# A change to a kernel

A Trainium2 kernel in Tile. Each change is traced through the code before it is run; then its result is given, and at the end why.

## The inputs

From the reference program:

~~~python
D_MODEL = 1024
BATCH = 1
SEQ = 512
DEPTH = 2
N_MIXERS = 2
N_SSD_LAYERS = (DEPTH + N_MIXERS - 1) // N_MIXERS
N_LRU_LAYERS = DEPTH // N_MIXERS
SSD_EXPAND = 2
SSD_D_INNER = SSD_EXPAND * D_MODEL
SSD_HEADDIM = 64
SSD_HEADS = SSD_D_INNER // SSD_HEADDIM
SSD_GROUPS = 4
SSD_HPG = SSD_HEADS // SSD_GROUPS
SSD_D_STATE = 128
SSD_CONV = 4
SSD_CHUNK = 128
SSD_CONV_DIM = SSD_D_INNER + 2 * SSD_GROUPS * SSD_D_STATE
SSD_IN_DIM = SSD_D_INNER + SSD_CONV_DIM + SSD_HEADS
LRU_WIDTH = 1280
LRU_HEADS = 10
LRU_BLOCK = LRU_WIDTH // LRU_HEADS
LRU_CONV = 4
LRU_C = 8.0
D_FF = 4 * D_MODEL
FFN_CONV = 3
EPS = 1e-6
N_EVEN = (DEPTH + 1) // 2
N_ODD = DEPTH // 2
HGRN_DIM = D_MODEL // 2
HGRN_HEAD_DIM = 128
HGRN_HEADS = HGRN_DIM // HGRN_HEAD_DIM
HGRN_CHUNK = 64
S5_DIM = D_MODEL - HGRN_DIM
S5_GROUP = 16
S5_GROUPS = S5_DIM // S5_GROUP
S5_STATE = 64
S5_DT_MIN = 1e-3
S5_DT_MAX = 1e-1
EVEN_IN = 4 * HGRN_DIM + S5_DIM
MLA_HEADS = 8
MLA_Q_RANK = 384
MLA_KV_RANK = 256
def setup_inputs(seed=0):
    out = dict(first_inputs(seed))
    for name, value in second_inputs(seed + 1).items():
        if name != "x":
            out[name + "_2"] = value
    return out
def setup_inputs(seed=0):
    import zlib
    import numpy as np
    out = dict(_drawn_inputs(seed))
    spreads = {}
    factors = {'ssd_conv_b': 3.292,
     'lru_b_gx': 8.0,
     'lru_b_ga': 8.0,
     'lru_b_out': 3.267,
     'ffn_conv_b': 3.815,
     'norm_mix_g_2': 6.161,
     'norm_ffn_g_2': 5.36,
     'final_norm_g_2': 8.309,
     'hgrn_lb_logits_2': 3.295,
     'hgrn_norm_g_2': 8.0,
     's5_a_re_2': 64.0,
     's5_a_im_2': 64.0,
     's5_log_dt_2': 64.0,
     's5_b_re_2': 64.0,
     's5_b_im_2': 64.0,
     's5_c_re_2': 64.0,
     's5_c_im_2': 64.0,
     's5_b_glu_2': 46.584,
     'mla_q_norm_g_2': 8.0,
     'mla_kv_norm_g_2': 8.0,
     'ffn_conv_b_2': 7.817}
    for name, (base, spread) in spreads.items():
        noise = np.random.default_rng([zlib.crc32(name.encode()), seed]).standard_normal(out[name].shape)
        drawn = base * np.exp(spread * noise) if base else spread * noise
        out[name] = __import__('jax').numpy.asarray(drawn.astype(out[name].dtype))
    for name, factor in factors.items():
        out[name] = (out[name] * factor).astype(out[name].dtype)
    return out
~~~

## The kernel

This version passes the check below. Parts that the changes do not touch are left out, as marked.

~~~python
import numpy as np
import concourse.bass as bass
import concourse.tile as tile
from concourse import mybir
from concourse.masks import make_identity
F32 = mybir.dt.float32
F32R = mybir.dt.float32r
I32 = mybir.dt.int32
AF = mybir.ActivationFunctionType
ALU = mybir.AluOpType
AX = mybir.AxisListType
PSUM = bass.MemoryType.PSUM
DRAM = bass.MemoryType.DRAM
P = 128
T = 512
KD = 8
EPS = 1e-6
FF1 = 32
FF2 = 22
def _cols(v):
    return np.ascontiguousarray(v.reshape(-1, P).T)
def _blocks(w):
    k, m = w.shape
    return w.reshape(k // P, P, m // P, P).transpose(0, 2, 1, 3)
def _pad_cols(w, m):
    return np.concatenate([w, np.zeros((w.shape[0], m - w.shape[1]), w.dtype)], 1)
def _chunks(w, order, per):
    b = _blocks(w)
    ks = np.array([k for k, _ in order])
    js = np.array([j for _, j in order])
    g = b[ks, js]
    n = len(order) // per
    return np.ascontiguousarray(
        g.reshape(n, per, P, P).transpose(0, 2, 1, 3).reshape(n, P, per * P))
def _up(w, js):
    kt = w.shape[0] // P
    return _chunks(w, [(k, j) for j in js for k in range(kt)], kt)
def _down(w, groups):
    return _chunks(w, [(k, j) for ks in groups for j in range(w.shape[1] // P) for k in ks], 8)
def _by_channel(n):
    return np.arange(n).reshape(-1, 8, 16).transpose(0, 2, 1).reshape(-1)
def _groups(*sizes):
    out, k = [], 0
    for n in sizes:
        out.append(tuple(range(k, k + n)))
        k += n
    return out
G_SSD = _groups(4, 4, 4, 2, 2)
G_LRU = _groups(4, 4, 2)
G_EVEN = [(4, 5, 6, 7), (0, 1), (2, 3)]
G_MLA = _groups(4, 2, 2)
G_FF = {FF1: _groups(*(4,) * 7, 2, 2), FF2: _groups(*(4,) * 5, 2)}
N_CHUNKS = (41 + 16) + (20 + 3 + 10) + 2 * 96 + 2 * 66 + (20 + 2 + 8) + (6 + 4 + 6 + 8)
class Vec:
    def __init__(self):
        self.at, self.parts, self.n = {}, [], 0
    def add(self, name, a):
        self.at[name] = (self.n, a.shape[1])
        self.parts.append(a)
        self.n += a.shape[1]
def layout(i):
    out, v = {}, Vec()
    def bc(a):
        return np.broadcast_to(a.reshape(1, -1), (P, a.size))
    for l in range(2):
# ... lines 66 to 96 left out
    def two(a, b):
        return np.concatenate([a, b], 0)
# ... lines 99 to 108 left out
    out["freq"] = np.ascontiguousarray(np.tile(f.astype(np.float32), 4).reshape(P, 1))
    return out, v.at
def weights(i, used):
# ... lines 112 to 126 left out
    parts.update(lin=lin, lg=lg, lout=_down(i["lru_w_out"][0], G_LRU))
    bc = _by_channel(512)
    w = i["even_w_in_2"][0]
    w = np.concatenate([w[:, :2048], w[:, 2048 + bc]], 1)
    kj = [(k, j) for j in range(16, 20) for k in range(KD)]
    kj += [(k, j) for k in range(KD) for j in range(8, 12)]
    for h in range(4):
        kj += [(k, j) for j in (4 + h, h, 12 + h) for k in range(KD)]
    wo = i["even_w_out_2"][0]
    wo = np.concatenate([wo[:512], wo[512 + bc]], 0)
    parts.update(ein=_chunks(w, kj, 8), glu=_down(i["s5_w_glu_2"][0][bc][:, bc], _groups(4)),
                 eout=_down(wo, G_EVEN))
    w = i["odd_w_in_2"][0]
# ... lines 140 to 161 left out
class Pool:
    def __init__(self, pool, allocs):
        self.pool, self.allocs = pool, allocs
    def tile(self, shape, dt, name, tag=None, bufs=None):
        kw = {k: v for k, v in (("tag", tag), ("bufs", bufs)) if v is not None}
        t = self.pool.tile(shape, dt, name=name, **kw)
        if tag is not None:
            self.allocs.setdefault((id(self), tag), []).append(t.tensor.name)
        return t
class Chunk:
    def __init__(self, halves):
        self.halves = halves
    def blk(self, n):
        hi, lo = self.halves[n // 4]
        s = slice((n % 4) * P, (n % 4) * P + P)
        return hi[:, s], lo[:, s]
class Weights:
    def __init__(self, c, ap):
        self.c, self.ap, self.n = c, ap, ap.shape[0]
        self.used, self.count, self.halves, self.raw = [], {}, [], None
        self.look, self.plan, self.done = 2, ("av",), 0
    def load(self):
        c, i = self.c, self.done // 2
        m = min(2, self.n - i)
        self.raw = c.wraw.tile([P, 2, 1024], F32, name="raw", tag="raw")
        if i:
            c.nc.sync.dma_start(self.raw[:, :m], self.ap[i:i + m].rearrange("j p f -> p j f"))
    def load_half(self, h):
        s = slice((h % 2) * T, (h % 2) * T + T)
        self.c.nc.sync.dma_start(self.raw[:, h // 2, s], self.ap[h // 2][:, s])
    def _half(self):
# ... lines 193 to 197 left out
        hi = c.wsp.tile([P, T], F32R, name="wh", tag="wh")
        lo = c.wsp.tile([P, T], F32R, name="wl", tag="wl")
# ... lines 200 to 207 left out
    def ahead(self, n):
        while self.done < min(n, 2 * self.n):
            self._half()
    def next(self, name):
        i = len(self.used)
        self.used.append((name, self.count.get(name, 0)))
        self.count[name] = self.count.get(name, 0) + 1
        self.ahead(2 * i + 2 + self.look)
        return Chunk(self.halves[2 * i:2 * i + 2])
class Flow:
    def __init__(self):
        self.t, self.q, self.n = 0.0, [], 0
    def spawn(self, gen, prio, delay=0.0, cond=None):
        self.q.append([prio, self.n, gen, self.t + delay, cond])
        self.n += 1
    def run(self):
        while self.q:
            ok = [e for e in self.q if e[4] is None or e[4]()]
            now = [e for e in ok if e[3] <= self.t]
            if not now:
                self.t = min(e[3] for e in ok)
                continue
            e = min(now, key=lambda v: (v[0], v[1]))
            try:
                r = next(e[2])
            except StopIteration:
                self.q.remove(e)
                continue
            self.t += r[0]
            e[3] = self.t + r[1]
            e[4] = r[2] if len(r) > 2 else None
def build(tc, nc, aps, at, stages):
# ... lines 240 to 243 left out
    with ExitStack() as st:
        def pool(name, bufs=1, space=None, **kw):
            if space is not None:
                kw["space"] = space
            return Pool(st.enter_context(tc.tile_pool(name=name, bufs=bufs, **kw)), c.allocs)
# ... lines 249 to 256 left out
        V, A, G, PE = nc.vector, nc.scalar, nc.gpsimd, nc.tensor
        W = Weights(c, aps["w"])
        nv = aps["vec"].shape[1]
        vec = const.tile([P, nv], F32, name="vec")
        x = [main.tile([P, T], F32, name=f"x{k}") for k in range(KD)]
# ... lines 262 to 271 left out
        def vc(name, j=0, n=1):
            o, m = at[name]
            assert j + n <= m
            return vec[:, o + j:o + j + n]
        ones = const.tile([P, P], F32, name="ones")
        G.memset(ones, 1.0)
        ident = const.tile([P, P], F32, name="ident")
        make_identity(nc, ident)
        epsb = const.tile([P, 1], F32, name="epsb")
        G.memset(epsb, EPS)
        eps4 = const.tile([P, 1], F32, name="eps4")
        G.memset(eps4, 4 * EPS)
        FINE = True
        HALF = (slice(0, 256), slice(256, 512))
        FULL = slice(0, T)
        def tmp(name, w=T, dt=F32):
            return wk.tile([P, w], dt, name=name, tag="t")
        def mmps(tag="mm"):
            if tag == "mm":
                return mmpool.tile([P, T], F32, name=tag, tag=tag)
            return c.ps.tile([P, T], F32, name=tag, tag=tag, bufs=c.psb[tag])
        def tt(o, a, b, op=ALU.mult, eng=None):
            (eng or V).tensor_tensor(o, a, b, op=op)
        def mm3(ps, w, xx, first, last):
            (wh, wl), (xh, xl) = w, xx
            PE.matmul(ps, lhsT=wh, rhs=xh, start=first, stop=False)
            PE.matmul(ps, lhsT=wh, rhs=xl, start=False, stop=False)
            PE.matmul(ps, lhsT=wl, rhs=xh, start=False, stop=last)
        def cut(xx, sl):
            return xx[0][:, sl], xx[1][:, sl]
        def proj(ps, ch, xs, k0=0):
            n = len(xs)
            for k in range(n):
                mm3(ps, ch.blk(k0 + k), xs[k], k == 0, k == n - 1)
        def split_to(hi, lo, src, eng=None):
            A.copy(hi, src)
            tt(lo, src, hi.bitcast(F32), ALU.subtract, eng=eng)
            return hi, lo
        def split(pl, src, name, bufs=1, eng=None):
            return split_to(pl.tile([P, T], F32R, name=name + "h", tag=name + "h", bufs=bufs),
                            pl.tile([P, T], F32R, name=name + "l", tag=name + "l", bufs=bufs), src, eng)
        def split_in(src, k):
            return split_to(main.tile([P, T], F32R, name=f"xh{k}", tag=f"xh{k}"),
                            main.tile([P, T], F32R, name=f"xl{k}", tag=f"xl{k}"), src)
        def add_square(s, t, k, sl=FULL, eng=None):
            if k == 0:
                A.activation(s[:, sl], t[:, sl], AF.Square)
            else:
                q = tmp("sq")
                A.activation(q[:, sl], t[:, sl], AF.Square)
                tt(s[:, sl], s[:, sl], q[:, sl], ALU.add, eng=eng)
        def log_exp():
            tc.keep_in_program_order(A.preload_act_table_set("natural_log_exp_and_others"))
        def inv_rms(r, s, n, sl=FULL, eps=None, load=True, fine=False):
            if load:
                log_exp()
            ps = mmps("ax")
            PE.matmul(ps[:, sl], lhsT=ones, rhs=s[:, sl], start=True, stop=True)
            A.activation(r[:, sl], ps[:, sl], AF.Ln, scale=1.0 / n, bias=epsb if eps is None else eps)
            A.activation(r[:, sl], r[:, sl], AF.Exp, scale=-0.5)
# ... lines 332 to 337 left out
        def new_s():
            return rpool.tile([P, T], F32, name="S", tag="S")
        def new_r():
            return rpool.tile([P, T], F32, name="R", tag="R")
        def rstd(tiles, n, eps=None, eng=None, r=None):
            s, r = new_s(), new_r() if r is None else r
            for k, t in enumerate(tiles):
                add_square(s, t, k, eng=eng)
            inv_rms(r, s, n, eps=eps, fine=FINE)
            return r
        class Entry:
            def __init__(self, gain):
                self.gain, self.xs, self.s, self.r = gain, [None] * KD, new_s(), None
                self.squared = False
            def put(self, k, sl=FULL, square=True):
                gk = vc(self.gain, k)
                if self.xs[k] is None:
                    self.xs[k] = (main.tile([P, T], F32R, name=f"xh{k}", tag=f"xh{k}"),
                                  main.tile([P, T], F32R, name=f"xl{k}", tag=f"xl{k}"))
                hi, lo = self.xs[k]
                self.last = A.activation(hi[:, sl], x[k][:, sl], AF.Identity, scale=gk)
                V.scalar_tensor_tensor(lo[:, sl], x[k][:, sl], gk, hi[:, sl].bitcast(F32),
                                       op0=ALU.mult, op1=ALU.subtract)
                if square:
                    add_square(self.s, x[k], k, sl, eng=G)
                    self.squared = True
            def norm(self, load=True):
                if self.r is None:
                    if not self.squared:
                        with tc.issue_after(self.last.ins):
                            for k in range(KD):
                                add_square(self.s, x[k], k)
                    self.r = new_r()
                    inv_rms(self.r, self.s, KD * P, load=load, fine=FINE)
                return self.r
# ... lines 373 to 385 left out
        def copy_first(a, ps, j):
            A.copy(a, ps)
        def drain(gen):
            for _ in gen:
                pass
        def post_end(name, hs, acc, gpost, nxt, units, xo=None):
# ... lines 392 to 396 left out
            chs = [W.next(name) for _ in range(n)]
            s, r = new_s(), new_r()
            def dn(j, h):
                sl = HALF[h]
                ps = mmps(c.dn)
                for k in range(n):
                    mm3(ps[:, sl], chs[j // per].blk((j % per) * n + k), cut(hs[k], sl), k == 0, k == n - 1)
                tt(acc[j][:, sl], ps[:, sl], acc[j][:, sl], ALU.add)
                add_square(s, acc[j], j, sl)
            def newx(k, h):
                sl = HALF[h]
                t = tmp("nx")
                tt(t[:, sl], acc[k][:, sl], r[:, sl], eng=G)
                V.scalar_tensor_tensor(x[k][:, sl], t[:, sl], vc(gpost, k), (xo or x)[k][:, sl],
                                       op0=ALU.mult, op1=ALU.add)
                nxt.put(k, sl)
            for j in range(KD):
                dn(j, 0)
            for j in range(3):
                dn(j, 1)
            inv_rms(r, s, KD * P, HALF[0], load=False)
            for j in range(3, KD):
                dn(j, 1)
            for k in range(KD):
                newx(k, 0)
            uc = [W.next(u) for u in units]
            up = [mmps() for _ in units]
            for k in range(KD):
                for u, ps in zip(uc, up):
                    mm3(ps[:, HALF[0]], u.blk(k), cut(nxt.xs[k], HALF[0]), k == 0, k == KD - 1)
                if k == 1:
                    inv_rms(r, s, KD * P, HALF[1], load=False)
            for k in range(KD):
                newx(k, 1)
            for u, ps in zip(uc, up):
                for k in range(KD):
                    mm3(ps[:, HALF[1]], u.blk(k), cut(nxt.xs[k], HALF[1]), k == 0, k == KD - 1)
            W.look = 2
            return up
        def res_end(name, hs, nxt):
            n = len(hs)
            per = 8 // n
            for j in range(KD):
                if j % per == 0:
                    ch = W.next(name)
                ps = mmps(c.dn)
                proj(ps, ch, hs, k0=(j % per) * n)
                tt(x[j], ps, x[j], ALU.add)
                nxt.put(j)
            return []
        def final_end(name, hs):
# ... lines 448 to 454 left out
            def dn(j, h):
                sl = HALF[h]
                ps = mmps(c.dn)
                for k in range(n):
                    mm3(ps[:, sl], chs[j // per].blk((j % per) * n + k), cut(hs[k], sl), k == 0, k == n - 1)
                tt(x[j][:, sl], ps[:, sl], x[j][:, sl], ALU.add)
                add_square(s, x[j], j, sl)
            def outs(h):
                sl = HALF[h]
                for k in range(0, KD, 2):
                    o = tmp("o").rearrange("p (j t) -> p j t", j=2)
                    for j in range(2):
                        V.scalar_tensor_tensor(o[:, j], x[k + j][:, sl], vc("final", k + j), r[:, sl],
                                               op0=ALU.mult, op1=ALU.mult)
                    nc.sync.dma_start(aps["out"][:, k:k + 2, sl], o)
            for j in range(KD):
                dn(j, 0)
            for j in range(3):
                dn(j, 1)
            inv_rms(r, s, KD * P, HALF[0], load=False)
            for j in range(3, KD):
                dn(j, 1)
            outs(0)
            inv_rms(r, s, KD * P, HALF[1], load=False)
            outs(1)
        def conv(name, src, nt, w, b):
            o = tmp(name)
            A.activation(o, src[:, nt - 1:], AF.Identity, scale=w[nt - 1], bias=b)
            for j in range(nt - 1):
                V.scalar_tensor_tensor(o, src[:, j:j + T], w[j], o, op0=ALU.mult, op1=ALU.add)
            return o
        def padded(name, nt):
            t = tmp(name, nt - 1 + T)
            G.memset(t[:, :nt - 1], 0.0)
            return t
# ... lines 490 to 505 left out
        def warm_up():
            ps = mmps("ax")
            for _ in range(11):
                PE.matmul(ps[:, :P], lhsT=ones, rhs=ones, start=True, stop=True)
        def token_major(pl, r):
            pt = mmps("ax")
            for q in range(4):
                PE.transpose(pt[:, q * 32:q * 32 + 32], r[:32, q * P:q * P + P], ident[:32, :32])
            rt = pl.tile([P, 4], F32, name="rt")
            V.tensor_copy(rt, pt[:, :P].rearrange("p (q e) -> p q e", e=32)[:, :, 0])
            return rt
        def ssd(pl, ent, pre, fin):
            NT = 24
            acc = x
            xs = ent.xs
            kept = dram.tile([P, KD, T], F32, name="kept")
            warm_up()
            U = pl.tile([P, P], F32, name="U")
            G.affine_select(U, ones, pattern=[[1, P]], base=0, channel_multiplier=-1,
                            compare_op=ALU.is_ge, fill=0.0)
            Lf = pl.tile([P, P], F32, name="Lf")
            G.affine_select(Lf, ones, pattern=[[-1, P]], base=0, channel_multiplier=1,
                            compare_op=ALU.is_gt, fill=0.0)
            L = pl.tile([P, P], F32R, name="L")
            V.tensor_copy(L, Lf)
            cwh = pl.tile([P, 5 * NT], F32, name="cwh")
            V.tensor_scalar(cwh, vc("scw", 0, 5 * NT), 0.5, None, op0=ALU.mult)
            def sm(name, dt=F32, w=P):
                return pl.tile([P, w], dt, name=name)
            dt, da, dtdec, etot = sm("dt"), sm("da"), sm("dtdec"), sm("etot")
            dah, dal = sm("dah", F32R), sm("dal", F32R)
            ecsh = pl.tile([32, T], F32R, name="ecsh")
            ecsl = pl.tile([32, T], F32R, name="ecsl")
            flow = Flow()
            st_ = Ctx()
            st_.quads, st_.downs, st_.normed = 0, 0, 0
            R, sums = [None], {}
            def dts(dtT):
                pt = mmps("ax")
                for q in range(4):
                    PE.transpose(pt[:, q * 32:q * 32 + 32], dtT[:, q * P:q * P + P], ident[:32, :32])
                v = tmp("dtv", P)
                tt(v.rearrange("p (q h) -> p q h", q=4), pt[:, :P].rearrange("p (q h) -> p q h", q=4),
                   vc("dtb", 0, 32).unsqueeze(1).to_broadcast([P, 4, 32]), ALU.add)
                softplus(dt, v, P)
                ea = tmp("ea", 32)
                A.activation(ea, vc("alog", 0, 32), AF.Exp)
                V.scalar_tensor_tensor(da.rearrange("p (q h) -> p q h", q=4),
                                       dt.rearrange("p (q h) -> p q h", q=4), -1.0,
                                       ea.unsqueeze(1).to_broadcast([P, 4, 32]), op0=ALU.mult, op1=ALU.mult)
                V.tensor_copy(dah, da)
                tt(dal, da, dah.bitcast(F32), ALU.subtract)
                yield 0.5, 8.0
                pd = mmps("ax")
                PE.matmul(pd[:, :P], lhsT=Lf, rhs=da, start=True, stop=True)
                PE.matmul(pd[:, P:2 * P], lhsT=ones, rhs=da, start=True, stop=True)
                dec = tmp("dec", P)
                A.activation(dec, pd[:, :P], AF.Exp)
                tt(dtdec, dt, dec)
                A.activation(etot, pd[:, P:2 * P], AF.Exp)
                pc = mmps("ax")
                for q in range(4):
                    PE.matmul(pc[:32, q * P:q * P + P], lhsT=da[:, q * 32:q * 32 + 32], rhs=U,
                              start=True, stop=True)
                ecs = tmp("ecs")
                A.activation(ecs[:32], pc[:32], AF.Exp)
                A.copy(ecsh, ecs[:32])
                tt(ecsl, ecs[:32], ecsh.bitcast(F32), ALU.subtract)
                yield 1.3, 0.0
            def pad_in(ps):
                pad = padded("cp", 4)
                tt(pad[:, 3:], ps, R[0])
                return pad
            def conv_silu(pad, ch, name, bufs):
                w = [cwh[:, t * NT + ch:t * NT + ch + 1] for t in range(5)]
                o = conv("co", pad, 4, w[:4], w[4])
                th = tmp("th")
                A.activation(th, o, AF.Tanh)
                y = pl.tile([P, T], F32, name=name, tag=name, bufs=bufs)
                V.scalar_tensor_tensor(y, th, 1.0, o, op0=ALU.add, op1=ALU.mult)
                return y
            def b3(a, n, m):
                return a.unsqueeze(2).to_broadcast([P, n, m])
            def bcs(g, B, C, out):
# ... lines 590 to 592 left out
                Bt = pl.tile([P, T], F32, name="Bt", tag="Bt", bufs=2)
                A.copy(Bt, pb)
                pcb = mmps("ax")
                for q in range(4):
                    s = slice(q * P, q * P + P)
                    PE.matmul(pcb[:, s], lhsT=B[:, s], rhs=C[:, s], start=True, stop=True)
                cbm = pl.tile([P, T], F32, name="cbm", tag="cbm", bufs=2)
                tt(cbm.rearrange("p (q l) -> p q l", q=4), pcb.rearrange("p (q l) -> p q l", q=4),
                   U.unsqueeze(1).to_broadcast([P, 4, P]))
                selr = pl.tile([32, 8, 64], F32R, name="selr", tag="selr", bufs=2)
# ... lines 603 to 607 left out
            def core(g, qd, bc, xc, zs, gated):
                Bt, cbm, C, selr = bc
                xdt = pl.tile([P, 4, 256], F32, name="xdt", tag="xdt", bufs=2)
                xdd = tmp("xdd"), tmp("xdd")
                for q2 in range(2):
                    px = mmps("ax")
                    for q in range(2):
                        for j in range(2):
                            PE.transpose(px[:, (2 * q + j) * P:(2 * q + j) * P + P],
                                         xc[j][:, (2 * q2 + q) * P:(2 * q2 + q) * P + P], ident)
                    p4 = px.rearrange("p (q h e) -> p q h e", q=2, h=4)
                    def hd(a):
                        a = a.rearrange("p (q h) -> p q h", q=4)[:, 2 * q2:2 * q2 + 2]
                        return a[:, :, 8 * g + 4 * qd:8 * g + 4 * qd + 4].unsqueeze(3).to_broadcast([P, 2, 4, 64])
                    tt(xdt[:, 2 * q2:2 * q2 + 2].rearrange("p q (h e) -> p q h e", h=4), p4, hd(dt))
                    tt(xdd[q2].rearrange("p (q h e) -> p q h e", q=2, h=4), p4, hd(dtdec))
                yield 1.2, 2.0
                def seg(q):
                    h0 = q * 32 + 8 * g + 4 * qd
                    pg = mmps("ax")
                    for n, d in enumerate((dah, dal)):
# ... lines 629 to 640 left out
                ent_ = pl.tile([P, 3, 256], F32, name="ent", tag="ent", bufs=2)
                for q in range(3):
# ... lines 643 to 645 left out
                    PE.matmul(d, lhsT=Bt[:, q * P:q * P + P], rhs=xdd[q // 2][:, (q % 2) * 256:(q % 2) * 256 + 256],
                              start=True, stop=True)
                    if q == 0:
                        A.copy(ent_[:, 0], d)
                    else:
                        hs_ = slice(q * 32 + 8 * g + 4 * qd, q * 32 + 8 * g + 4 * qd + 4)
                        tt(ent_[:, q].rearrange("p (h e) -> p h e", h=4),
                           ent_[:, q - 1].rearrange("p (h e) -> p h e", h=4), b3(etot[:, hs_], 4, 64))
# ... lines 654 to 658 left out
                for q in range(4):
                    for e in range(4):
                        PE.matmul(py[e // 2][64 * (e % 2):64 * (e % 2) + 64, q * P:q * P + P],
                                  lhsT=xdt[:, q, e * 64:e * 64 + 64], rhs=sc[q][:, e * P:e * P + P],
                                  start=True, stop=True)
                    if q < 2:
                        sc.append(seg(q + 2))
                    yield 1.4, 0.5
                for jj in range(2):
                    j = 2 * qd + jj
                    ch = 4 * g + j
                    po = mmps("ax")
                    for q in range(1, 4):
                        s = slice(q * P, q * P + P)
                        PE.matmul(po[:, s], lhsT=ent_[:, q - 1, jj * P:jj * P + P], rhs=C[:, s], start=True, stop=True)
                    pe = mmps("ax")
                    PE.matmul(pe[:, P:], lhsT=selr[:, j * P:j * P + P], rhs=ecsh[:, P:], start=True, stop=False)
                    PE.matmul(pe[:, P:], lhsT=selr[:, j * P:j * P + P], rhs=ecsl[:, P:], start=False, stop=True)
                    be = tmp("be")
                    A.copy(be[:, P:], pe[:, P:])
                    tt(be[:, P:], po[:, P:], be[:, P:])
                    y = tmp("yy")
                    V.scalar_tensor_tensor(y, xc[jj], vc("sd", ch), py[jj], op0=ALU.mult, op1=ALU.add)
                    tt(y[:, P:], y[:, P:], be[:, P:], ALU.add)
                    tt(zs[jj], y, zs[jj])
                    if j == 0:
                        sums[g] = new_s()
                    add_square(sums[g], zs[jj], j)
                    gated.append(zs[jj])
                    yield 1.0, 0.0
                st_.quads += 1
                if qd == 0:
                    return
                rg = new_r()
                yield 0.0, 8.0
                inv_rms(rg, sums[g], 4 * P, eps=eps4)
                yield 0.9, 4.0, lambda: st_.downs >= g
                hs = []
                for j in range(4):
                    n = tmp("yn")
                    V.scalar_tensor_tensor(n, gated[j], vc("snorm", 4 * g + j), rg, op0=ALU.mult, op1=ALU.mult)
                    hs.append(split(pl, n, "hs", bufs=4, eng=G if g < 3 else None))
                st_.normed += 1
                yield 0.9, 0.0
                if g < 3:
                    def dn():
                        for n, d in enumerate(down("sout", hs, acc, copy_first if g == 0 else None)):
                            yield d + ((lambda: st_.quads == 8) if g == 2 and n == 2 else None,)
                        st_.downs += 1
                    flow.spawn(dn(), 5, 6.0)
                else:
                    drain(down("sout", hs[:2], acc))
                    st_.hs = hs[2:]
            def unit(tag="mm"):
                ps = mmps(tag)
                proj(ps, W.next("sin"), xs)
                return ps
            def dense():
                pd = unit()
                pre = [unit(), unit()]
                R[0] = ent.norm()
                pre += [unit("y"), unit("y")]
                dtT = pl.tile([32, T], F32, name="dtT", tag="xdt", bufs=2)
                tt(dtT, pd[:32], R[0][:32])
                flow.spawn(dts(dtT), 0, 24.0)
                yield 26.0, 0.0
                pre = [pad_in(ps) for ps in pre]
                def one():
                    if pre:
                        return pre.pop(0), 0.0
                    return pad_in(unit()), 5.2
                for k in range(KD):
                    nc.sync.dma_start(kept[:, k], x[k])
                for g in range(4):
                    ps, d = one()
                    B = conv_silu(ps, 16 + g, "B", 1)
                    yield d, 0.0
                    ps, d = one()
                    C = conv_silu(ps, 20 + g, "C", 2)
                    bc, gated = [], []
                    flow.spawn(bcs(g, B, C, bc), 0, 9.0)
                    yield d, 0.0
                    for qd in range(2):
                        n = 2 * g + qd
                        yield 0.0, 0.0, lambda: st_.quads >= n - 1 and st_.normed >= g - 1 + qd
                        xc, zs = [], []
                        for j in range(2):
                            ps, d = one()
                            xc.append(conv_silu(ps, 4 * g + 2 * qd + j, "xc", 5))
                            yield d, 0.0
                        for j in range(2):
                            ps, d = unit(), 5.2
                            z = tmp("z")
                            tt(z, ps, R[0])
                            th = tmp("th")
                            A.activation(th, z, AF.Tanh, scale=0.5)
                            zt = pl.tile([P, T], F32, name="zs", tag="zs", bufs=7)
                            V.scalar_tensor_tensor(zt, th, 1.0, z, op0=ALU.add, op1=ALU.mult)
                            zs.append(zt)
                            yield d, 0.0
                        flow.spawn(core(g, qd, bc, xc, zs, gated), 0, 4.0)
            flow.spawn(dense(), 3)
            flow.run()
            xo = []
            for k in range(KD):
                t = pl.tile([P, T], F32, name="xo", tag="zs" if k < 7 else "xc", bufs=7 if k < 7 else 5)
                nc.scalar.dma_start(t, kept[:, k])
                xo.append(t)
            return fin("sout", st_.hs, acc, "norm_mix_post0", xo)
        def lru(pl, ent, pre, fin):
            acc = [pl.tile([P, T], F32, name=f"acc{j}") for j in range(KD)]
            NH = 10
            xs = ent.xs
            flow = Flow()
            pre = list(pre)
            def more(n):
                for _ in range(n):
                    ps = mmps("ax")
                    proj(ps, W.next("lin"), xs)
                    pre.append(ps)
            more(1)
            r = ent.norm()
            more(2)
            psp, nsp = pl.tile([P, NH], F32, name="psp"), pl.tile([P, NH], F32, name="nsp")
# ... lines 783 to 785 left out
            lneg, lcb = pl.tile([P, 3 * NH], F32, name="lneg"), pl.tile([P, NH], F32, name="lcb")
# ... lines 787 to 793 left out
            hb = pl.tile([P, 2 * NH], F32, name="hb")
            V.tensor_scalar(hb, vc("lbg", 0, 2 * NH), 0.5, None, op0=ALU.mult)
            hseq, held, done = {}, [None], [0]
            def unit():
                if pre:
                    return pre.pop(0)
                ps = mmps()
                proj(ps, W.next("lin"), xs)
                return ps
            def gates(pair, xb, xbs):
                hold = []
                for h in pair:
                    if h % 4 == 0:
                        held[0] = W.next("lg")
                    for n in range(2):
                        ps = mmps("ax")
                        mm3(ps, held[0].blk(2 * (h % 4) + n), xbs[h], True, True)
                        gt = tmp("gt")
                        A.activation(gt, ps, AF.Tanh, scale=0.5, bias=hb[:, NH * n + h:NH * n + h + 1])
# ... lines 813 to 824 left out
                for n, h in enumerate(pair):
# ... lines 826 to 828 left out
                    hh = pl.tile([P, T], F32, name=f"h{h}")
# ... lines 830 to 833 left out
            def dense():
                for p in range(0, NH, 2):
                    xb, xbs = {}, {}
                    yield 0.0, 0.0, lambda: done[0] >= p // 2 - 1
                    for h in (p, p + 1):
                        ps = unit()
                        pad = tmp("cp", 3 + T)
                        G.tensor_copy(pad[:, :3], lneg[:, 3 * h:3 * h + 3])
                        tt(pad[:, 3:], ps, r)
                        o = conv("co", pad, 4, [vc("lcw", NH * t_ + h) for t_ in range(4)], lcb[:, h:h + 1])
                        xb[h], xbs[h] = o, split(pl, o, "xb", bufs=4)
                        yield 5.2, 0.0
                    flow.spawn(gates((p, p + 1), xb, xbs), 0, 9.0)
                prev = None
                for q, grp in enumerate((range(4), range(4, 8), range(8, 10))):
                    hs = []
                    for h in grp:
                        ps = unit()
                        t = tmp("t")
                        tt(t, ps, r)
                        A.activation(t, t, AF.Gelu_apprx_tanh, bias=vc("lbin", h))
                        yield 5.2, 0.0, lambda: h in hseq
                        tt(t, t, hseq[h])
                        hs.append(split(pl, t, "hs", bufs=7))
                    if prev is not None:
                        yield from down("lout", prev, acc, bias_first if q == 1 else None)
                    prev = hs
                held[0] = prev
            def bias_first(a, ps, j):
                A.activation(a, ps, AF.Identity, bias=vc("lbout", j))
            flow.spawn(dense(), 3)
            flow.run()
            return fin("lout", held[0], acc, "norm_mix_post1")
        TWOPI = 2.0 * np.pi
        MAGIC = 1.5 * 2.0 ** 23
        def parts_2pi():
            left, out = TWOPI, []
            for _ in range(3):
                e = np.floor(np.log2(left)) - 7
                p = np.floor(left / 2.0 ** e) * 2.0 ** e
                out.append(float(p))
                left -= p
            return out + [float(left)]
        def sincos(sin, cos, ang, k):
            V.tensor_scalar(k, ang, 1.0 / TWOPI, MAGIC, op0=ALU.mult, op1=ALU.add)
            V.tensor_scalar(k, k, MAGIC, None, op0=ALU.subtract)
            for p in parts_2pi():
                V.scalar_tensor_tensor(ang, k, -p, ang, op0=ALU.mult, op1=ALU.add)
            PI = float(np.nextafter(np.float32(np.pi), np.float32(0)))
            V.tensor_scalar(ang, ang, PI, -PI, op0=ALU.min, op1=ALU.max)
            A.activation(sin, ang, AF.Sin)
            A.activation(k, ang, AF.Sin, scale=0.5)
            tt(k, k, k)
            V.tensor_scalar(cos, k, -2.0, 1.0, op0=ALU.mult, op1=ALU.add)
        NG = 32
        s5t = dram.tile([4, P, 4608], F32, name="s5t")
        kpad = dram.tile([NG, 16, 240], F32, name="kpad")
        def s5_tables(pl):
            def sm(name, w=NG):
                return pl.tile([P, w], F32, name=name)
# ... lines 894 to 917 left out
            def n_(a, n):
                return a[:, n * NG:(n + 1) * NG]
# ... lines 920 to 923 left out
            def cmul(orr, oi, xr, xi, yr, yi, u, w, eng=None):
                tt(u, xr, yr, eng=eng)
                tt(w, xi, yi, eng=eng)
                tt(orr, u, w, ALU.subtract, eng=eng)
                tt(u, xr, yi, eng=eng)
                tt(w, xi, yr, eng=eng)
                tt(oi, u, w, ALU.add, eng=eng)
# ... lines 931 to 973 left out
            def v3(a):
                return a.rearrange("p (g h) -> p g h", g=8)
            for m in range(4):
                gs = slice(8 * m, 8 * m + 8)
                def big(name, w, bufs=1):
                    return pl.tile([P, w], F32, name=name, tag=name, bufs=bufs)
                def b3(a, n):
                    return a[:, gs].unsqueeze(2).to_broadcast([P, 8, n])
                bc = tmp("bc")
                nc.scalar.dma_start(bc, aps["s5bc"][m])
                B, B2, C, C2 = (bc[:, n * P:n * P + P] for n in range(4))
                bb, bb2, u = (big(n, P) for n in ("bb", "bb2", "bu"))
                tt(v3(bb), v3(B), b3(cre, 16))
# ... lines 987 to 998 left out
                def pw4(a, nn):
                    return (a.rearrange("p (n g) -> p g n", g=NG)[:, gs].unsqueeze(3)
                            .to_broadcast([P, 8, nn, 16]))
                def f4(a, nn):
                    return v3(a).unsqueeze(2).to_broadcast([P, 8, nn, 16])
                def r4(a, nn):
                    return a[:, :8 * nn * 16].rearrange("p (g n h) -> p g n h", g=8, n=nn)
                H, W_ = big("HD", 1152), big("W_", 1152)
# ... lines 1007 to 1020 left out
                D, W_ = big("HD", 1152), big("W_", 1152)
# ... lines 1022 to 1030 left out
                for g in range(8):
                    a_, q_ = 32 * (g % 4), (g // 4) * P
                    PE.matmul(pk[a_:a_ + 32, q_:q_ + P], lhsT=bbp[:, g], rhs=D3[:, g, :P], start=True, stop=True)
                ks = tmp("ks", 256)
                A.copy(ks, pk[:, :256])
# ... lines 1036 to 1061 left out
        def even(pl, ent, pre, fin):
            def sm(name, w):
                return pl.tile([P, w], F32, name=name)
            pre, xs = list(pre), ent.xs
            while len(pre) < 4:
                ps = mmps("mm" if len(pre) < 3 else "ax")
                proj(ps, W.next("ein"), xs)
# ... lines 1069 to 1092 left out
            ud = dram.tile([4, P, 8, 64], F32, name="ud")
            yd = dram.tile([4, P, 8, 64], F32, name="yd")
            def by_channel(d, m):
                return d[m].rearrange("(j h) g c -> (h g) j c", j=8)
            hs, z, ys, sent = [None] * 4, [None] * 4, [None] * 4, [0]
            live, ready, ph = [0], [False], [0, 0, 0]
            def v3(a):
                return a.rearrange("p (g h) -> p g h", g=8)
            def unit():
                if pre:
                    return pre.pop(0)
                ps = mmps()
                proj(ps, W.next("ein"), xs)
                return ps
            vt = [pl.tile([P, T], F32, name=f"v{q}") for q in range(4)]
            def dense():
                for m in range(4):
                    ps = unit()
                    uj = tmp("uj")
                    tt(uj.rearrange("p (j c) -> p j c", j=8), ps.rearrange("p (c j) -> p j c", j=8),
                       r.rearrange("p (c j) -> p j c", j=8))
                    nc.sync.dma_start(by_channel(ud, m), uj.rearrange("p (j c) -> p j c", j=8))
                    yield 0.0 if m < 3 else 20.8, 0.0
                    flow.spawn(s5(m), 1, 8.0)
                pv = [mmps("mm" if q < 3 else "ax") for q in range(4)]
                for kk in range(4):
                    ch = W.next("ein")
                    for k2 in range(2):
                        k = 2 * kk + k2
                        wh, wl = ch.halves[k2]
                        for q in range(4):
                            xh, xl = cut(xs[k], slice(q * P, q * P + P))
                            PE.matmul(pv[q], lhsT=xh, rhs=wh, start=k == 0, stop=False)
                            PE.matmul(pv[q], lhsT=xl, rhs=wh, start=False, stop=False)
                            PE.matmul(pv[q], lhsT=xh, rhs=wl, start=False, stop=k == KD - 1)
                    if kk < 3:
                        yield 5.2, 0.0
                rt = token_major(pl, r)
                for q in range(4):
                    A.activation(vt[q], pv[q], AF.Identity, scale=rt[:, q:q + 1])
                yield 5.2, 0.0
                for h in range(4):
                    yield 0.0, 0.0, lambda: live[0] < 2
                    live[0] += 1
                    t = []
                    for n in range(3):
                        ps = unit()
                        p = pl.tile([P, T], F32, name=f"pr{n}", tag=f"pr{n}", bufs=2)
                        tt(p, ps, r)
                        t.append(p)
                        if n == 0:
                            gate(h, p)
                        yield 5.2, 0.0
                    flow.spawn(head(h, *t), 0, 3.0)
                ready[0] = True
            keys = {}
            def gate(h, f):
# ... lines 1150 to 1162 left out
                kd = pl.tile([P, T], F32, name="kd", tag="kd", bufs=2)
# ... lines 1164 to 1168 left out
            def head(h, f, q, g):
# ... lines 1170 to 1183 left out
                at_ = pl.tile([P, T], F32, name="att", tag="att", bufs=1)
# ... lines 1185 to 1190 left out
                st = pl.tile([P, 7, P], F32, name="st", tag="st", bufs=2)
# ... lines 1192 to 1224 left out
            def s5(m):
                yield 0.0, 0.0, lambda: ph[0] >= m and ph[2] >= m - 1
                W1 = pl.tile([P, 1024], F32, name="sE", tag="sE", bufs=1)
                nc.sync.dma_start(W1, s5t[m][:, :1024])
                up = pl.tile([P, 8, 64], F32, name="up", tag="up", bufs=2)
                nc.sync.dma_start(up, ud[m])
                yield 0.0, 4.0, lambda: ph[1] >= m
                W2 = pl.tile([P, 1536], F32, name="sR", tag="sR", bufs=1)
# ... lines 1233 to 1238 left out
                X = tmp("X")
                A.copy(X, pX)
                yield 1.8, 2.0, lambda: ph[2] >= m
                W3 = pl.tile([P, 2048], F32, name="sD", tag="sD", bufs=1)
# ... lines 1243 to 1245 left out
                def swapped(a):
                    p = mmps("ax")
                    PE.matmul(p, lhsT=swap, rhs=a, start=True, stop=True)
                    return p
# ... lines 1250 to 1282 left out
                z[m] = pl.tile([P, T], F32, name=f"z{m}")
# ... lines 1284 to 1302 left out
                def dn():
                    yield from down("eout", ys, x)
                    sent[0] = 4
# ... lines 1306 to 1309 left out
        def mla(pl, ent, pre, fin):
            SC = 192 ** -0.5
            xs = ent.xs
            flow = Flow()
            def keep(name, w=T, dt=F32, tag=None, bufs=1):
                return pl.tile([P, w], dt, name=name, tag=tag or name, bufs=bufs)
            posi = wk.tile([P, T], I32, name="posi", tag="t")
# ... lines 1317 to 1336 left out
            def unit():
                ps = mmps()
                proj(ps, W.next("oin"), xs)
                if r[0] is None:
                    r[0] = ent.norm()
                return ps
            def down_in(g, n, out):
                for k in range(n):
                    ps = unit()
                    t = tmp("lat")
                    tt(t, ps, r[0])
                    out.append(t)
            def lat_norm(g, out):
                n = len(out)
                rr = rstd(out, n * P, r=keep("r" + g))
                sp = []
                for k, t in enumerate(out):
                    gk = vc(g, k)
                    hi, lo = keep(f"{g}h{k}", dt=F32R), keep(f"{g}l{k}", dt=F32R)
                    A.activation(hi, t, AF.Identity, scale=gk)
                    V.scalar_tensor_tensor(lo, t, gk, hi.bitcast(F32), op0=ALU.mult, op1=ALU.subtract)
                    sp.append((hi, lo))
                return sp, rr
            def rotary(t, o):
                p = mmps("ax")
                PE.matmul(p, lhsT=perm, rhs=t, start=True, stop=True)
                u = tmp("ru")
                tt(u, p, sinT)
                tt(o, t, cosT, eng=G)
                tt(o, o, u, ALU.add)
# ... lines 1367 to 1369 left out
            def latent_out(state, name, sp, rr, tag, bufs):
                if state[0] is None or state[2] == state[1]:
                    state[0], state[2] = W.next(name), 0
                ps = mmps()
                proj(ps, state[0], sp, k0=state[2] * len(sp))
                state[2] += 1
                o = keep(tag, tag=tag, bufs=bufs)
                tt(o, ps, rr)
                return o
            def dense():
                lkv, lq = [], []
                for k in range(2):
                    ps = unit()
                    t = tmp("lat")
                    tt(t, ps, r[0])
                    lkv.append(t)
                    yield 5.2, 0.0
                for k in range(3):
                    ps = unit()
                    t = tmp("lat")
                    tt(t, ps, r[0])
                    lq.append(t)
                    if k == 0:
                        ckv, rkv = lat_norm("kvng", lkv)
                    yield 5.2, 0.0
                ps = unit()
                t = tmp("kr")
                tt(t, ps, r[0])
                cq, rq = lat_norm("qng", lq)
                yield 5.2, 0.0
                rt = token_major(pl, rkv)
                ch = [W.next("ukv"), W.next("ukv")]
                for hf in range(2):
                    for q in range(4):
                        b = slice(q * P, q * P + P)
                        ps = mmps()
                        for k in range(2):
                            (xh, xl), (wh, wl) = ckv[k], ch[k].halves[hf]
                            PE.matmul(ps, lhsT=xh[:, b], rhs=wh, start=k == 0, stop=False)
                            PE.matmul(ps, lhsT=xl[:, b], rhs=wh, start=False, stop=False)
                            PE.matmul(ps, lhsT=xh[:, b], rhs=wl, start=False, stop=k == 1)
                        A.activation(vt[q][:, hf * T:hf * T + T], ps, AF.Identity, scale=rt[:, q:q + 1])
                        yield 1.3, 0.0
                    if hf == 0:
                        rotary(t, kr)
                sq, sk = [None, 2, 0], [None, 4, 0]
                for hp in range(4):
                    yield 0.0, 0.0, lambda: live[0] < 2
                    qr = latent_out(sq, "uq", cq, rq, "qr", 1)
                    yield 2.0, 0.0
                    for e in range(2):
                        qn = latent_out(sq, "uq", cq, rq, "qn", 3)
                        yield 2.0, 0.0
                        kn = latent_out(sk, "ukv", ckv, rkv, "kn", 3)
                        yield 1.3, 0.0
                        if e == 0:
                            qrr = keep("qrr", tag="qrr", bufs=2)
                            rotary(qr, qrr)
                        live[0] += 1
                        flow.spawn(attend(2 * hp + e, qn, qrr, kn), 0, 2.0)
                        yield 0.0, 0.0, lambda: live[0] < 3
# ... lines 1431 to 1448 left out
                def turn(i, p):
                    n = (i + 1) * P
                    pt = mmps("ax")
                    for j in range(i + 1):
                        PE.transpose(pt[:, j * P:j * P + P], p[:, j * P:j * P + P], ident)
                    A.copy(p[:, :n], pt[:, :n])
                def values(i, p):
                    if not po:
                        po.append(mmps("ax"))
                    for j in range(i + 1):
                        PE.matmul(po[0][:, i * P:i * P + P], lhsT=vt[j][:, h * P:h * P + P],
                                  rhs=p[:, j * P:j * P + P], start=j == 0, stop=j == i)
# ... lines 1461 to 1485 left out
        def ffn(pl, ent, pre, fin, n, side=None):
            l, block = n % 2, 1 + n // 2
            if block == 1:
                nb, cw, cb = FF1, f"fcw{l}", f"fcb{l}"
                acc = [pl.tile([P, T], F32, name=f"acc{j}") for j in range(KD)]
# ... lines 1491 to 1495 left out
            def convd(ps, ch, nm):
                pad = padded("p" + nm, 3)
                tt(pad[:, 2:], ps, r)
                return conv("c" + nm, pad, 3, [vc(cw, t * nch + ch) for t in range(3)], vc(cb, ch))
            def step():
                if side is not None:
                    next(side, None)
            def unit(tag="mm", now=True):
                ps = mmps(tag)
                proj(ps, W.next(f"up{n}"), xs)
                if now:
                    step()
                return ps
# ... lines 1509 to 1541 left out
        GAIN = {"ssd": "norm_mix_pre0", "ffn0": "norm_ffn_pre0", "lru": "norm_mix_pre1", "ffn1": "norm_ffn_pre1",
                "even": "norm_mix_g_20", "ffn2": "norm_ffn_g_20", "mla": "norm_mix_g_21", "ffn3": "norm_ffn_g_21"}
        UNITS = {"ffn2": ["up2"] * 3, "ffn0": ["up0"] * 3, "lru": ["lin"] * 3, "ffn1": ["up1"] * 3, "even": ["ein"] * 3}
        BANKS = {"ssd": dict(ax=3, y=2), "lru": dict(ax=5), "even": dict(ax=5), "mla": dict(ax=5)}
        PLAN = {"lru": ("vg",)}
        ent, pre = Entry(GAIN[stages[0]]), []
# ... lines 1548 to 1551 left out
        for n, s in enumerate(stages):
            nxt = Entry(GAIN[stages[n + 1]]) if n + 1 < len(stages) else None
            def fin(name, hs, acc=None, gpost=None, xo=None):
                if acc is not None:
                    return post_end(name, hs, acc, gpost, nxt, UNITS[stages[n + 1]], xo)
                if nxt is not None:
                    return res_end(name, hs, nxt)
                return final_end(name, hs)
# ... lines 1560 to 1562 left out
            with tc.tile_pool(name=s, bufs=1, reuse_waits="tile") as sb, \
                    tc.tile_pool(name=s + "ps", bufs=1, space=PSUM, reuse_waits="tile") as ps:
# ... lines 1565 to 1573 left out
def in_order(tc, nc, allocs):
    first = {}
    for i in nc.cur_bb.bb.instructions:
        for o in i.outs:
            if isinstance(o, mybir.BassSymbolicTensorAccessPattern):
                first.setdefault(o.bass_ap.tensor.name, i)
    for names in allocs.values():
        w = [first[n] for n in names if n in first]
        for a, b in zip(w[:-1], w[1:]):
            tc.add_manual_dep(b, a.name, mybir.DependencyInfo(
                mybir.DependencyClass.NoSync, mybir.DependencyReason.DATA), reason="buffers in order")
STAGES = ("ssd", "ffn0", "lru", "ffn1", "even", "ffn2", "mla", "ffn3")
def kernel(**inputs):
# ... lines 1587 to 1591 left out
    aps = {n: nc.dram_tensor(n, a.shape, mybir.dt.from_np(a.dtype), kind="ExternalInput").ap()
           for n, a in arrays.items()}
    aps["w"] = nc.dram_tensor("w", (N_CHUNKS, P, 1024), F32, kind="ExternalInput").ap()
    aps["out"] = nc.dram_tensor("out", (P, KD, T), F32, kind="ExternalOutput").ap()
# ... lines 1596 to 1602 left out
~~~

## The check

Each version is built for the chip and then run in the instruction-level simulator with its race detector on. The run must end, and the outputs must be finite and agree with the reference within bounds. A version can fail by a data race, a semaphore race, a deadlock, NaN or inf, wrong values, a read of memory that it has not written, or a refusal by the build. The simulator fills memory that was never written with NaN and refuses most reads of bytes that still belong to an earlier tile. Tile gives a tile its slot at its first write; tiles of one tag take their slots in the order in which the code first writes them, while other ready work may be reordered; a deadlock over slots is found when the kernel is built.

## Change 1, to the kernel above

~~~diff
--- before.py
+++ after.py
@@ -540,6 +540,7 @@
             st_ = Ctx()
             st_.quads, st_.downs, st_.normed = 0, 0, 0
             R, sums = [None], {}
+            DTS = 42.0
             def dts(dtT):
                 pt = mmps("ax")
                 for q in range(4):
@@ -720,9 +721,9 @@
                 pre += [unit("y"), unit("y")]
                 dtT = pl.tile([32, T], F32, name="dtT", tag="xdt", bufs=2)
                 tt(dtT, pd[:32], R[0][:32])
-                flow.spawn(dts(dtT), 0, 24.0)
+                pre = [pad_in(ps) for ps in pre]
+                flow.spawn(dts(dtT), 0, DTS)
                 yield 26.0, 0.0
-                pre = [pad_in(ps) for ps in pre]
                 def one():
                     if pre:
                         return pre.pop(0), 0.0
~~~

### Trace

1. The hunks, in order.
- Hunk 1 adds the Python constant `DTS = 42.0` in `ssd`; no buffer is touched.
- Hunk 2 moves `pre = [pad_in(ps) for ps in pre]` above the spawn and above `yield 26.0, 0.0`. It touches four PSUM tiles (two of tag "mm", two of tag "y"), `R[0]` and four `cp` tiles [P, 515] of `wk` tag "t". The delay of `dts` goes from 24.0 to 42.0, which moves every write of `dt`, `da`, `dah`, `dal`, `dtdec`, `etot`, `ecsh`, `ecsl` and the read of `dtT` (tag "xdt", bufs=2) later in the traced program.

2. Is the moved `pad_in` fed? `R[0] = ent.norm()` and all four `unit` calls stand above it. `G.memset(t[:, :nt - 1], 0.0)` and `tt(pad[:, 3:], ps, R[0])` fill all 515 columns. Operands are unchanged: one PSUM input on VectorE, GpSimd on SBUF only. The VectorE neighbour in front is `tt(dtT, pd[:32], R[0][:32])`, whose second input is SBUF and first PSUM, so it has only one SBUF input. Nothing is missing here.

3. Old order under `Flow`. `dense` starts at t=0 and spawns `dts` ready at 24. The yield sets t=26; `dts` (prio 0) beats `dense` (prio 3), its first part runs, t=26.5, and its second part is ready at 34.5.

4. New order. `dts` is ready at 0+42=42. `dense` resumes at t=26.
- B pops `pre[0]`, d=0. C pops `pre[1]`; `bcs(0)` is spawned ready at 26+9=35; t=26.
- qd=0, n=0: the condition `st_.quads >= -1 and st_.normed >= -1` holds.
- Both xc pop `pre[2]`, `pre[3]`, d=0; t=26.
- The z units cost 5.2 each: t=31.2, then 36.4.
- At 36.4 `bcs(0)` is ready and has prio 0, so it runs first. Its yields are left out. Call the time it adds b.
- `dense` resumes at 36.4+b and spawns `core(0, 0)` ready at 40.4+b. In the same step it reaches the qd=1 yield, n=1, with condition `st_.quads >= 0 and st_.normed >= 0`, which holds.

5. Does `core(0, 0)` run before `dts`, which writes the `dt` it reads? Its ready time may be below 42, but `Flow.run` picks an entry only when t has reached it. At 36.4+b `core` is not ready, being 4.0 ahead, so `dense` goes on. `pre` is now empty, `one()` returns `pad_in(unit()), 5.2`, and t becomes 41.6+b.
- At that point `core` is ready. `dts` is ready only if 41.6+b >= 42, that is b >= 0.4.
- If both are ready, `min` on `(v[0], v[1])` picks `dts`, spawned earlier.
- If b < 0.4, `core` is traced first, and `hd(dt)` and `hd(dtdec)` read tiles with no earlier writer.
The yields of `bcs` are left out, so b cannot be fixed; both cases are carried on.

6. Case b >= 0.4. At time t0 >= 42 the first part of `dts` writes `dt`, `da`, `dah`, `dal`, and ends with `yield 0.5, 8.0`: t = t0+0.5, second part ready at t0+8.5. `dtdec` is written only in the second part, by `tt(dtdec, dt, dec)`. `core(0, 0)` is ready with no condition and prio 0, so it runs at t0+0.5, ahead of `dense` and ahead of that second part. Its first segment holds `tt(xdd[q2].rearrange(...), p4, hd(dtdec))`, reading heads 0 to 3 of `dtdec` for q = 0..3. No instruction has written `dtdec` earlier in the trace.

7. Could a large b rescue it? The second part is ready no earlier than 42+0.5+8 = 50.5. `core` would have to be spawned about 45.3 or later (`dense` adds 5.2 before the next pick), so `bcs` would have to hold `dense` back by some 9 units. Its printed work is four matmuls, copies and a mask, and printed yields for such work are near 1. In the old order the second part was ready at 34.5 and ran at 36.4, before the spawn of `core`; that margin is what the new delay removes.

8. What the read meets. Dependencies follow the traced order, so the later write of `dtdec` is ordered after this read, not before it; this is no race. `dtdec` has no slot written under its name at that point: the bytes are unwritten or belong to another tile.

9. Slots. `dtT` holds one "xdt" slot until `dts` reads it, and `core(0, 0)` takes the second; `core(0, 1)` comes after the first part of `dts`. The four pads lived across `dts` before in time, and are now consumed at t=26 by `conv_silu`. The bufs of `wk` are left out, and no cycle shows in the printed lines.

10. Weighing. In both cases of step 5, `core(0, 0)` reads `dtdec` before its writer; for b < 0.4 it reads `dt` too. This is fixed by the Python order, so certain on every schedule. The expected first failure is a read of unwritten memory; NaN in `xdd` or a refusal at build for a read with no writer are the lesser alternatives.

Verdict before the run: it reads memory that it has not written, or goes out of bounds (chance of passing: 7 in 100).

### Result

The version read memory that it had not written, or went out of bounds.

~~~text
RuntimeError: Attempt to read data for sbuf tensor dtdec_187 (id: 48) accessed memory that's uninitialized
~~~

## Trying a fix

Step 6 found it: `dtdec_187` in the message is the `dtdec` that `hd(dtdec)` reads in `core(0, 0)`, before the second part of `dts` writes it. `DTS = 42.0` is the fault. A delay of 30.0 traces both parts first and keeps `dts` later than 24.0.

~~~diff
--- before.py
+++ after.py
@@ -541,5 +541,5 @@
             st_.quads, st_.downs, st_.normed = 0, 0, 0
             R, sums = [None], {}
-            DTS = 42.0
+            DTS = 30.0
             def dts(dtT):
                 pt = mmps("ax")
~~~

The first part of `dts` runs at 31.2 and its second is ready at 39.7. `dense` spawns `core(0, 0)` near 36.9 plus the time of `bcs`, then spends 5.2; `dts`, spawned earlier, wins the tie. The gap between cores stays near the old one, so the two "y" banks see no new overlap. `bcs(0)` now precedes the second part, as it did in the failing run, which named no tile of it. Left-out yields and slot counts are the remaining risk. Chance of passing: 87 in 100.

The patched version passed the check.

The run confirms that with `DTS = 30.0` the writer of `dtdec` comes first, and that the moved `pad_in` is sound in simulation; it was not run on a chip. It cures the fault and adds no edge. It gives up 12 of the 18 units of extra delay. Nothing but the clock keeps the order: the spawn of `core` still has no condition on `dts`. What the forecast says of `bcs` rests on left-out yields.

## Why change 1 failed

The rule, from the code and the message: Tile orders a read only after writes traced before it, and here `Flow.run` sets that order by its clock. Before the change nothing but that clock protected the read: the delay of 24.0 put the second part of `dts` at 36.9 (26.5 + 2 × 5.2), ahead of the spawn of `core(0, 0)`, which has no condition on `dts`.

A chip would be harmed too (not run): `xdd` would be built from leftover SBUF bytes and feed the `ent_` matmuls.

The trace in hindsight. The forecast was right, by the real cause. Step 6 decided it. Two steps hold a false detail, and neither bears on the verdict. Step 7 says that in the old order the second part ran at 36.4; `dense` resumed at 26.5 there, so it ran at 36.9. Step 9 says that the four pads lived across `dts` before; in the old order they were made and consumed at t=26.5, between its two parts.

The message names `dtdec`, not `dt`, although `hd(dt)` stands first in `core`; so `dt` was likely written, the case b >= 0.4 of step 5. It also settles step 7 (`bcs` did not hold `dense` back enough) and step 10 (no refusal at build, no NaN first). Steps 4, 5 and 7 rested on the left-out yields of `bcs`, step 7 on a guess at their size, and step 9 on the left-out bufs of `wk`; the patched version's pass shows no slot cycle from the moved pads at a delay of 30.0.

To carry over. When a change moves a spawn delay or a yield in a generator scheduler that decides the traced order, replay its clock by hand and check that each tile's writer is traced before its first reader. A reader spawned with a delay and no condition on its producer is the place to test.
